# A change to a kernel

A Trainium2 kernel in raw Bass. Each change is traced through the code before it is run; then its result is given, and at the end why.

## The inputs

From the reference program:

~~~python
D_MODEL = 1024
BATCH = 1
SEQ = 256
DEPTH = 2
DEC_BATCH = 8
DEC_SEQ = 4
PAST_LEN = 1024
PAGE_SIZE = 128
HEAD_DIM = 64
N_HEADS = D_MODEL // HEAD_DIM
H_SB = N_HEADS // 2
H_MOBA = N_HEADS - H_SB
MOBA_BLOCK = 256
MOBA_TOPK = 3
NSA_HQ = N_HEADS
NSA_HKV = 4
NSA_GROUP = NSA_HQ // NSA_HKV
CMP_BLOCK = 32
CMP_STRIDE = 16
CMP_HIDDEN = 256
SLC_BLOCK = 64
SLC_TOPK = 16
WINDOW = 512
D_FF = ((8 * D_MODEL + 3 * 256 - 1) // (3 * 256)) * 256
ROPE_THETA = 10000.0
NORM_EPS = 1e-6
SB_QBLOCK = 128
GATHER_QBLOCK = 16
N_EVEN = (DEPTH + 1) // 2
N_ODD = DEPTH // 2
EVEN_IN = 3 * N_HEADS * HEAD_DIM
ODD_IN = NSA_HQ * HEAD_DIM + 6 * NSA_HKV * HEAD_DIM + 3 * NSA_HQ
NEG_BIG = -1e30
FORCE_SCORE = 1e9
kernel_name = 'hybrid_stickbreak_moba_nsa_step'
_drawn_inputs = setup_inputs
def setup_inputs(seed: int = 0) -> dict:
    key = jax.random.key(seed)
    ks = jax.random.split(key, 24)
    n_pages = PAST_LEN // PAGE_SIZE
    n_pool = (5 * DEC_BATCH * n_pages + 3) // 4
    win_eff = min(WINDOW, PAST_LEN)
    f32 = jnp.float32
    def nrm(k, shape, scale=1.0):
        return jax.random.normal(k, shape, f32) * scale
    def gain(k, shape):
        return 1.0 + 0.02 * jax.random.normal(k, shape, f32)
    page_table = jax.random.permutation(ks[0], n_pool)[:DEC_BATCH * n_pages].reshape(DEC_BATCH, n_pages).astype(jnp.int32)
    return {
        'x_prompt': nrm(ks[1], (BATCH, SEQ, D_MODEL)),
        'x_sample': nrm(ks[2], (DEC_BATCH, DEC_SEQ, D_MODEL)),
        'cache_kv0': nrm(ks[3], (N_EVEN, n_pool, PAGE_SIZE, 2, N_HEADS, HEAD_DIM)),
        'cache_kv1': nrm(ks[4], (N_ODD, n_pool, PAGE_SIZE, 4, NSA_HKV, HEAD_DIM)),
        'state_win': nrm(ks[5], (N_ODD, DEC_BATCH, win_eff, 2, NSA_HKV, HEAD_DIM)),
        'page_table': page_table,
        'g_mix0': gain(ks[6], (N_EVEN, D_MODEL)),
        'w_in0': nrm(ks[7], (N_EVEN, D_MODEL, EVEN_IN), D_MODEL ** -0.5),
        'g_q0': gain(ks[8], (N_EVEN, HEAD_DIM)),
        'g_k0': gain(ks[9], (N_EVEN, HEAD_DIM)),
        'w_out0': nrm(ks[10], (N_EVEN, N_HEADS * HEAD_DIM, D_MODEL), (N_HEADS * HEAD_DIM) ** -0.5),
        'g_mix1': gain(ks[11], (N_ODD, D_MODEL)),
        'w_in1': nrm(ks[12], (N_ODD, D_MODEL, ODD_IN), D_MODEL ** -0.5),
        'g_q1': gain(ks[13], (N_ODD, HEAD_DIM)),
        'g_k1': gain(ks[14], (N_ODD, 3, HEAD_DIM)),
        'cmp_pe': nrm(ks[15], (N_ODD, 2, CMP_BLOCK, HEAD_DIM), 0.1),
        'cmp_w1': nrm(ks[16], (N_ODD, 2, CMP_BLOCK * HEAD_DIM, CMP_HIDDEN), (CMP_BLOCK * HEAD_DIM) ** -0.5),
        'cmp_w2': nrm(ks[17], (N_ODD, 2, CMP_HIDDEN, HEAD_DIM), CMP_HIDDEN ** -0.5),
        'w_out1': nrm(ks[18], (N_ODD, NSA_HQ * HEAD_DIM, D_MODEL), (NSA_HQ * HEAD_DIM) ** -0.5),
        'g_ffn': gain(ks[19], (DEPTH, D_MODEL)),
        'w_gu': nrm(ks[20], (DEPTH, D_MODEL, 2 * D_FF), D_MODEL ** -0.5),
        'w_down': nrm(ks[21], (DEPTH, D_FF, D_MODEL), D_FF ** -0.5),
    }
def setup_inputs(seed=0):
    import zlib
    import numpy as np
    out = dict(_drawn_inputs(seed))
    spreads = {}
    factors = {'g_mix0': 2.722,
     'g_q0': 8.0,
     'g_k0': 5.224,
     'g_mix1': 2.819,
     'g_q1': 8.0,
     'g_k1': 4.141,
     'g_ffn': 2.985,
     'cmp_pe': 4.449}
    for name, (base, spread) in spreads.items():
        noise = np.random.default_rng([zlib.crc32(name.encode()), seed]).standard_normal(out[name].shape)
        drawn = base * np.exp(spread * noise) if base else spread * noise
        out[name] = __import__('jax').numpy.asarray(drawn.astype(out[name].dtype))
    for name, factor in factors.items():
        out[name] = (out[name] * factor).astype(out[name].dtype)
    return out
~~~

## The kernel

This version passes the check below. Parts that the changes do not touch are left out, as marked.

~~~python
from contextlib import ExitStack
import concourse.bass as bass
from concourse import mybir
import numpy as np
F32 = mybir.dt.float32
I32 = mybir.dt.int32
ALU = mybir.AluOpType
ACT = mybir.ActivationFunctionType
AX = mybir.AxisListType.X
P = 128
D = 1024
KD = D // P
TP, NB, NQ = 256, 8, 4
TS = NB * NQ
T = TP + TS
PAST, PAGE = 1024, 128
NPG = PAST // PAGE
HD, NH, NKV = 64, 16, 4
DFF = 2816
FT = DFF // P
# ... lines 21 to 30 left out
SC = HD ** -0.5
NEG = -1e30
WT = (P, P, TS)
SLOTS = 3
SLOTW = 4096
PCMP_BANKS = (0, 1, 6, 7)
GU_FIRST, GU_BODY = 2, SLOTS
SP_ITS = (FT // 2 - SLOTS) // SLOTS
# ... lines 39 to 44 stand in the diff
    c["mean"] = np.full((P, P), 1.0 / D)
    r = np.arange(P)
    same = (r[:, None] // 16 == r[None, :] // 16) & (r[:, None] % 4 == r[None, :] % 4)
    c["group"] = same * 1.0
    q = r[:, None]
    k = np.arange(P)[None, :]
    diag = np.where(k <= q, 0.0, NEG)
# ... lines 52 to 65 left out
    for name, per in (("0", 32), ("1", 64)):
        ok, past = [], []
        for g in range(NB * per // P):
            b = g * (P // per) + q // per
            ok.append((tok // NQ == b) & (tok % NQ <= q % NQ))
            past.append((tok // NQ == b) & (tok % NQ < q % NQ))
# ... lines 72 to 79 left out
    at, off = 0, {}
    for name, a in c.items():
        off[name] = (at, a.shape[1])
        at += a.shape[1]
    return np.ascontiguousarray(np.concatenate(list(c.values()), 1).astype(np.float32)), off
def trunk(nc, off, x_prompt, x_sample, cache_kv0, cache_kv1, state_win, page_table, w_in0, w_out0, w_in1, w_out1,
# ... lines 86 to 88 left out
    with ctx:
        def sb(name, cols, dt=F32, rows=P):
            return ctx.enter_context(nc.sbuf_tensor(name, [rows, cols], dt))
        def sem(name):
            return ctx.enter_context(nc.semaphore(name))
        hT = sb("hT", KD * T)[:].rearrange("p (k t) -> p k t", t=T)
        xT = sb("xT", KD * T)[:].rearrange("p (k t) -> p k t", t=T)
        oT = xT
        ring = sb("ring", SLOTS * SLOTW)[:].rearrange("p (s n) -> p s n", s=SLOTS)
        proj_t = sb("proj", 3 * N0)
        proj = proj_t[:].rearrange("p (t n) -> p t n", t=3)
# ... lines 100 to 103 left out
        qT = sb("qT", KD * T)[:].rearrange("p (k t) -> p k t", t=T)
        kT = sb("kT", KD * T)[:].rearrange("p (k t) -> p k t", t=T)
        x2T, sqT = qT, kT
        big = sb("big", 2 * 8 * 512)
        KT = big[:].rearrange("p (b i n) -> p b i n", b=2, i=8)
        actT = big[:, 0:FT * T].rearrange("p (f t) -> p f t", t=T)
        KC = big[:].rearrange("p (b i o n) -> p b i o n", b=2, i=8, o=8)
        XTp = big[:, 0:8 * P].rearrange("p (i o n) -> p i o n", i=8, o=8)
        PTp = big[:, 2048:4096].rearrange("p (b n) -> p b n", b=2)
        R = sb("rows", 4 * RW)[:].rearrange("p (r n) -> p r n", r=4)
        pq = sb("pq", 2944)
        qb0 = pq[:, 0:2048].rearrange("p (b i c) -> p b i c", b=NB, i=8)
        PT0 = pq[:, 0:2304].rearrange("p (y c n) -> p y c n", y=2, c=9)
        qb1 = pq[:, 0:1024].rearrange("p (b i c) -> p b i c", b=NB, i=2)
# ... lines 118 to 123 stand in the diff
        kcp = sb("kcp", NKV * NCP)[:].rearrange("p (h n) -> p h n", h=NKV)
        vcp = sb("vcp", KVW)
        w2 = sb("w2", 4 * HD)[:].rearrange("p (k h n) -> p k h n", k=2, h=2)
        ct = sb("ct", sum(n for _, n in off.values()))
        gc = sb("gc", 4 * KD)
        gr = sb("gr", 6 * HD)
        pec = sb("pec", 32)
        cb = sb("cb", 4)
        rt = sb("rt", 3)
        rst = R[:, 3, 0:T]
        smp_t = sb("smp", 2 * P)
        smp = smp_t[:].rearrange("p (b n) -> p b n", b=2)
        pages = sb("pages", NB * NPG, I32, 1)
# ... lines 137 to 142 left out
        ps = [ctx.enter_context(nc.psum_tensor(f"ps{i}", [P, 512], F32)) for i in range(8)]
# ... lines 144 to 148 left out
        def rep(ap, axis, n):
            a = ap.unsqueeze(axis)
            shape = list(a.shape)
            shape[axis] = n
            return a.broadcast_to(shape)
        s_page, s_x, s_first, s_const, s_kv, s_out, s_w1 = (sem(n) for n in ("s_page", "s_x", "s_first", "s_const", "s_kv", "s_out", "s_w1"))
        s_slot = [sem(f"s_slot{i}") for i in range(SLOTS)]
        s_half = [sem(f"s_half{i}") for i in range(SLOTS)]
        x_t, x_e, y_t, y_e = sem("x_turned"), sem("x_kept"), sem("y_turned"), sem("y_kept")
        n_sq = [sem(f"squares{i}") for i in range(4)]
        n_ps = [sem(f"meansq{i}") for i in range(4)]
        n_rc = [sem(f"recip{i}") for i in range(4)]
        n_rs = [sem(f"rstd{i}") for i in range(4)]
        n_x = [sem(f"normed{i}") for i in range(4)]
        L2 = range(2)
        in_p, in_e, in_q = ([sem(f"{n}{i}") for i in L2] for n in ("in_done", "in_kept", "in_sample_kept"))
        q_rc, q_rs, q_d = [sem(f"qk_recip{i}") for i in L2], [sem(f"qk_rstd{i}") for i in L2], [sem(f"roped{i}") for i in L2]
        t_p, t_e = [sem(f"qk_turned{i}") for i in L2], [sem(f"qk_kept{i}") for i in L2]
        a_s, a_g, a_m = [sem(f"pscores{i}") for i in L2], sem("psigmoids"), [sem(f"pmax{i}") for i in L2]
        a_e, a_w, a_t = [sem(f"pexp{i}") for i in L2], [sem(f"pweights{i}") for i in L2], [sem(f"pturned{i}") for i in L2]
        a_te, a_pv, a_oe = [sem(f"pkept{i}") for i in L2], [sem(f"pvdone{i}") for i in L2], [sem(f"pokept{i}") for i in L2]
        qb_z, qb_d = [sem(f"qb_zero{i}") for i in L2], [sem(f"qb_ready{i}") for i in L2]
        k_p, k_a, k_d = ([sem(f"{n}{i}") for i in range(3)] for n in ("k_turned", "k_kept_act", "k_kept_dve"))
        k_s, k_n = [sem(f"dscores{i}") for i in L2], [sem(f"dnew{i}") for i in L2]
        r_sg, r_ps = sem("dsigmoids"), [sem(f"scores_read{i}") for i in L2]
        r_m, r_e = [sem(f"dmax{i}") for i in L2], [sem(f"dexp{i}") for i in L2]
        r_w, r_t, r_te = [sem(f"dweights{i}") for i in L2], [sem(f"dturned{i}") for i in L2], [sem(f"dkept{i}") for i in L2]
        v_c, v_x = [sem(f"pv_chunk{i}") for i in L2], [sem(f"heads_picked{i}") for i in L2]
        v_t, v_e = [sem(f"o_turned{i}") for i in L2], [sem(f"o_kept{i}") for i in L2]
        i_m, i_e, i_w, i_p = sem("cmp_max"), sem("cmp_exp"), sem("cmp_probs"), sem("importance")
        i_r = sem("importance_read")
        c_b, c_be, c_h, c_he, c_w, c_we = (sem(n) for n in ("cmp_bias", "cmp_bias_kept", "cmp_hidden", "cmp_silu", "cmp_out", "cmp_kept"))
        p_h, p_he, p_w, p_we = (sem(n) for n in ("pcmp_hidden", "pcmp_silu", "pcmp_out", "pcmp_kept"))
        g_s, g_d, g_l, g_p = sem("gates_done"), sem("gates_stored"), sem("gates_rows"), sem("gates_prompt")
        o_p, o_e = [sem(f"out_done{i}") for i in L2], [sem(f"out_added{i}") for i in L2]
# ... lines 184 to 189 stand in the diff
        ROPED = ([(1, 512, 8, 0), (3, 1536, 8, 1)],
                 [(0, 0, 8, 2), (1, 512, 8, 2), (2, NQ1, 4, 3), (3, NQ1 + 2 * KVW, 4, 4), (4, NQ1 + 4 * KVW, 4, 5)])
        def full_chunks(l, pos):
            return sum(nin[l][n] == 512 for n in IN_ORDER[l][:pos + 1])
        w_in = [w_in0[0].rearrange("(k p) n -> p k n", p=P), w_in1[0].rearrange("(k p) n -> p k n", p=P)]
        w_out = [w_out0[0].rearrange("(k p) n -> p k n", p=P), w_out1[0].rearrange("(k p) n -> p k n", p=P)]
        w1_h = cmp_w1[0].rearrange("k (i p) n -> p k i n", p=P)
        plan = []
        for i, n in enumerate(IN_ORDER[0]):
            plan.append((("in", 0, n), in_p[0], 3 * (i + 1)))
        plan.insert(1, (("late",), None, 0))
        for cc in range(16):
            plan.append((("k0", cc), k_p[0], 8 * (cc + 1)))
            if cc in (2, 3):
                plan.append((("w1r", cc - 2), None, 0))
        steps, nc_steps = [], 0
        for bp in range(NB // 2):
            if bp % 2 == 0:
                steps.append(("turn", bp // 2))
            for quarter in range(4):
                steps.append(("v", bp, quarter))
                if 4 * bp + quarter >= 2:
                    for _ in range(4):
                        steps.append(("c", nc_steps))
                        nc_steps += 1
            steps.append(("pick", bp))
            if bp >= 1:
                steps.append(("back", bp - 1))
        steps += [("c", n) for n in range(nc_steps, 8 * (NB + 1))]
        steps.append(("back", 3))
        for step in steps:
            if step[0] == "v":
                plan.append((("v0", step[1], step[2]), v_c[0], 4 * step[1] + step[2] + 1))
            elif step[0] == "c" and step[1] % 8 == 0 and step[1] // 8 < NB:
                plan.append((("cmp", step[1] // 8), k_p[1], step[1] + 8))
        def ffn_plan(l):
            for n in range(2):
                plan.append((("out", l, n), o_p[l], 4 * (n + 1)))
# ... lines 228 to 234 stand in the diff
        for k in range(2):
            plan.append((("w1", k), p_h, 2 * (k + 1)))
        order = [("k1", 0), ("k1", 1)]
        for g in range(4):
            order += [("k1", 2 * g + 2)] if g < 3 else []
            order += [("v1", 2 * g - 2), ("v1", 2 * g - 1)] if g >= 1 else []
            order += [("k1", 2 * g + 3)] if g < 3 else []
        order += [("v1", 6), ("v1", 7)]
        for kind, b in order:
            plan.append(((kind, b),) + ((k_p[2], 6 * (b + 1)) if kind == "k1" else (v_c[1], 2 * (b // 2) + 2)))
        ffn_plan(1)
        place, landed, fill = {}, {}, [0] * SLOTS
        landed_half, fill_half = {}, [0] * SLOTS
        ringed = [e for e in plan if e[2]]
        def n_dmas(name):
            return {"k0": 4, "v0": 4, "gu": 2, "cmp": NPG, "k1": NPG // 2 + 1, "v1": NPG // 2 + 1}.get(name[0], 1)
        for i, e in enumerate(ringed):
            s = i % SLOTS
            fill[s] += 16 * n_dmas(e[0])
            place[e[0]], landed[e[0]] = s, fill[s]
            if e[0][0] in ("k1", "v1"):
                fill_half[s] += 16 * (NPG // 2)
                landed_half[e[0]] = fill_half[s]
        def take(eng, *name):
            s = place[name]
            eng.wait_ge(s_slot[s], landed[name])
# ... lines 261 to 266 stand in the diff
        def page_jobs1(slot, kind, b):
            c = cache_kv1[0].rearrange("g s kv h d -> g s kv (h d)")
            return [(slot[:, r * KVW:(r + 1) * KVW], (c, b, r, 2 + (kind == "v1"))) for r in range(NPG)]
        def kept_k1(eng, b, i):
            if b % 2 == 0 and i % 2 == 1:
                eng.wait_ge(k_d[2], 3 * (b // 2) + i // 2 + 1)
            else:
                eng.wait_ge(k_a[2], 9 * (b // 2) + (3 + i + 1 if b % 2 else i // 2 + 1))
        block = ctx.enter_context(nc.Block())
        @block.sync
        def _(sp):
            n_first = off["group"][0]
            sp.dma_start(ct[:, 0:n_first], consts[:, 0:n_first]).then_inc(s_first, 16)
            for t in range(2):
                sp.dma_start(proj[:, t, 0:D], x_prompt[0, t * P:(t + 1) * P, :]).then_inc(s_x, 16)
            sp.dma_start(proj[0:TS, 2, 0:D], x_sample.rearrange("b q d -> (b q) d")).then_inc(s_x, 16)
            sp.dma_start(gc[:], gcol).then_inc(s_first, 16)
            sp.dma_start(pages[:], page_table.rearrange("b n -> (b n)").unsqueeze(0)).then_inc(s_page, 16)
            def late_constants():
                sp.dma_start(ct[:, n_first:], consts[:, n_first:]).then_inc(s_const, 16)
                sp.dma_start(gr[:], grow).then_inc(s_const, 16)
                sp.dma_start(pec[:], pecol).then_inc(s_const, 16)
                sp.dma_start(w2[:, :, :, :], cmp_w2[0].rearrange("k (h p) n -> p k h n", p=P)).then_inc(s_const, 16)
            sp.wait_ge(s_page, 16)
            i = 0
            for name, _, _ in plan:
                kind = name[0]
                if kind == "gu" and SLOTS <= name[2] < SLOTS + SP_ITS * SLOTS:
                    l, n = name[1:]
                    if n == SLOTS:
                        w = w_gu[l].rearrange("(k p) n -> p k n", p=P)
                        with sp.Fori(0, SP_ITS) as it:
                            for m in range(SLOTS):
                                s = (i + m) % SLOTS
                                sp.wait_ge(u_p[l], 2 * SLOTS * it + 2 * (m + 1))
                                d = ring[:, s, :].rearrange("p (k n) -> p k n", k=8)
                                for j in range(2):
                                    sp.dma_start(d[:, :, j * 256:(j + 1) * 256],
                                                 w[:, :, bass.ds(SLOTS * 256 * it + (j * DFF + (SLOTS + m) * 256), 256)]
# ... lines 306 to 311 left out
                if kind == "w1r":
                    if name[1] == 0:
                        sp.wait_ge(t_p[0], 12)
                        sp.wait_ge(s_kv, 48)
                        for t in range(3):
                            sp.dma_start(proj[:, t, 0:8 * CH].rearrange("p (i n) -> p i n", n=CH),
                                         w1_h[:, t // 2, 8 * (t % 2):8 * (t % 2) + 8, :]).then_inc(s_w1, 16)
                    else:
                        sp.wait_ge(a_pv[0], NH)
                        for t in range(2):
                            sp.dma_start(proj[:, t, 8 * CH:12 * CH].rearrange("p (i n) -> p i n", n=CH),
# ... lines 323 to 330 stand in the diff
                if kind == "in":
                    l, n = name[1:]
                    w = nin[l][n]
                    jobs = [(slot[:, 0:8 * w].rearrange("p (k n) -> p k n", k=8), w_in[l][:, :, n * 512:n * 512 + w])]
                elif kind == "out":
                    l, n = name[1:]
                    jobs = [(slot.rearrange("p (k n) -> p k n", k=8), w_out[l][:, :, n * 512:(n + 1) * 512])]
                elif kind == "gu":
# ... lines 339 to 343 left out
                elif kind == "down":
# ... lines 345 to 348 left out
                elif kind in ("k0", "v0"):
# ... lines 350 to 357 left out
                elif kind == "cmp":
                    c = cache_kv1[0].rearrange("g s (two kv) h d -> g s two (kv h d)", two=2)
                    jobs = [(slot[:, r * 512:(r + 1) * 512], (c, name[1], r, 0)) for r in range(NPG)]
                elif kind in ("k1", "v1"):
                    b, v = name[1], int(kind == "v1")
                    jobs = page_jobs1(slot, kind, b)[:NPG // 2]
                    jobs.append((slot[:, NPG * KVW:(NPG + NWB) * KVW].rearrange("p (r n) -> p r n", r=NWB),
# ... lines 365 to 368 left out
                for dst, src in jobs:
                    if isinstance(src, tuple):
                        c, b, pg, part = src
                        src = c[page(sp, b, pg), :, part, :].rearrange("g s n -> (g s) n")
                    sp.dma_start(dst, src).then_inc(s_slot[s], 16)
        @block.tensor
        def _(pe):
            mm = nc.tensor.matmul
# ... lines 377 to 386 left out
            def mean_rows(i):
                pe.wait_ge(n_sq[i], KD)
# ... lines 389 to 395 left out
            def mean_cols(i):
                pe.wait_ge(n_sq[i], KD)
# ... lines 398 to 400 left out
            def project_in(l):
                for i, n in enumerate(IN_ORDER[l]):
                    w = nin[l][n]
                    src = take(pe, "in", l, n)[:, 0:8 * w].rearrange("p (k n) -> p k n", k=8)
# ... lines 405 to 424 left out
            def turn_qk(l, lo, hi):
# ... lines 426 to 438 left out
                if hi < 11 or l == 0:
                    pe.wait_ge(t_e[l], hi)
            def prompt0():
                def scores(h):
# ... lines 443 to 449 left out
                    mm(ps[h % 2][:, P:3 * P], q[:, P:2 * P], k[:, 0:2 * P], start=True, stop=True).then_inc(a_s[0], 1)
# ... lines 451 to 457 left out
                def values(h):
# ... lines 459 to 464 left out
                    mm(o[:, P:2 * P], proj[:, 1, v:v + HD], PTp[:, h % 2, 256:384], start=False, stop=True).then_inc(a_pv[0], 1)
# ... lines 466 to 474 left out
            def decode_k0():
                pe.wait_ge(qb_d[0], 1)
                for cc in range(17):
                    if cc < 16:
                        src = take(pe, "k0", cc)
# ... lines 480 to 517 left out
            def turn_weights0(g):
                pe.wait_ge(r_w[0], 2 * (g + 1))
                for i in range(6):
# ... lines 521 to 524 left out
                    for c in range(c0, min(c0 + 4, 9)):
                        w = P if c < 8 else TS
                        last = turn(ps[7][0:w, (c - c0) * P:(c - c0 + 1) * P], R[:, 3 * y, c * P:c * P + w])
                    last.then_inc(r_t[0], 1)
                pe.wait_ge(r_te[0], 6 * (g + 1))
            def values0(bp, quarter):
                if quarter == 0 and bp >= 1:
                    pe.wait_ge(v_x[0], bp)
                src = take(pe, "v0", bp, quarter)
                for r in range(2):
                    c = quarter * 2 + r
                    for b2 in range(2):
                        q = 32 * (2 * (bp % 2) + b2)
                        for y in range(2):
                            lo = b2 * 64 + y * 32
                            a = (b2 * 2 + r) * D + y * 512
                            last = mm(ps[5][lo:lo + 32, :], PT0[:, y, c, q:q + 32], src[:, a:a + 512], start=c == 0, stop=False)
                if quarter == 3:
                    for b2 in range(2):
                        q = 32 * (2 * (bp % 2) + b2)
                        for y in range(2):
                            lo = b2 * 64 + y * 32
                            last = mm(ps[5][lo:lo + 32, :], PT0[0:TS, y, 8, q:q + 32],
                                      proj[0:TS, 2, 2 * D + y * 512:2 * D + (y + 1) * 512], start=False, stop=True)
                last.then_inc(v_c[0], 1)
            def project_out(l):
                for n in range(2):
                    src = take(pe, "out", l, n).rearrange("p (k n) -> p k n", k=8)
                    for j in range(4):
# ... lines 554 to 556 left out
                        for k in range(KD):
                            last = mm(ps[4 + j][:, 0:T], src[:, k, j * P:(j + 1) * P], oT[:, k, :], start=k == 0, stop=k == KD - 1)
                        last.then_inc(o_p[l], 1)
            def ffn(l):
                def gate_up(n, it=0):
                    slot = place[("gu", l, n)]
                    pe.wait_ge(s_slot[slot], 32 * it + landed[("gu", l, n)])
                    src = ring[:, slot, :].rearrange("p (k n) -> p k n", k=8)
                    for j in range(2):
                        f = 2 * n + j
                        if f >= 3:
                            pe.wait_ge(u_u[l], 2 * GU_BODY * it + f - 2)
                        for y in range(2):
                            for k in range(KD):
                                if f == 0 and y == 0:
                                    pe.wait_ge(n_x[2 * l + 1], k + 1)
                                last = mm(ps[2 * (f % 3) + y][:, 0:T], src[:, k, y * 256 + j * P:y * 256 + (j + 1) * P],
                                          x2T[:, k, :], start=k == 0, stop=k == KD - 1)
                        last.then_inc(u_p[l], 1)
                        if f == 0:
                            mean_cols(2 * l + 1)
                for n in range(GU_FIRST):
                    gate_up(n)
# ... lines 580 to 595 stand in the diff
                if b >= 1:
                    pe.wait_ge(c_we, 2 * b)
                for par in range(2):
                    for kp in range(2):
                        for hf in range(2):
                            h = 2 * kp + par
                            last = mm(ps[6][par * 64:par * 64 + 64, kp * NCS:(kp + 1) * NCS], w2[:, 0, hf, :],
                                      hid[:, hf, h * NCS:(h + 1) * NCS], start=hf == 0, stop=hf == 1)
                last.then_inc(c_w, 1)
            def second_v(b):
                pe.wait_ge(c_he, 4 * b + 4)
                pe.wait_ge(c_we, 2 * b + 1)
                for h in range(NKV):
                    for hf in range(2):
                        last = mm(ps[6][0:NCS, P + h * HD:P + (h + 1) * HD], hid[:, hf, h * NCS:(h + 1) * NCS], w2[:, 1, hf, :],
# ... lines 611 to 613 left out
            def compress(n):
                bb, i = n // 8, n % 8
                if n == 0:
# ... lines 617 to 619 left out
                    for j in range(4):
                        last = mm(ps[0][:, j:j + 1], pew[:, j * P:(j + 1) * P], C("mean", 0, 1), start=True, stop=True)
                    last.then_inc(c_b, 1)
                    pe.wait_ge(c_be, 1)
                if bb < NB:
                    if i == 0:
                        cmp_src[0] = take(pe, "cmp", bb)
# ... lines 627 to 634 left out
                if bb >= 1:
# ... lines 636 to 643 left out
                    for o in range(8 * (i % 2), 8 * (i % 2) + 8):
                        last = mm(ps[j % 2][:, 0:NKV * NCS], w1r(j // 2, o)[:, (j % 2) * P:(j % 2 + 1) * P],
# ... lines 646 to 655 left out
            def compress_prompt():
                for k in range(2):
# ... lines 658 to 660 left out
                    src = take(pe, "w1", k).rearrange("p (i n) -> p i n", i=16)
# ... lines 662 to 726 left out
            def compressed_and_new(g):
                if g >= 1:
                    pe.wait_ge(r_ps[1], g)
                for b2 in range(2):
                    b, lo = 2 * g + b2, 64 * b2
# ... lines 732 to 754 left out
            def importance(g):
# ... lines 756 to 758 left out
                mm(ps[4][:, 0:64], C("group"), R[:, 2, (g % 2) * 256:(g % 2) * 256 + 64], start=True, stop=True).then_inc(i_p, 1)
            def turn_weights1(g):
# ... lines 761 to 763 left out
                for i in range(4):
# ... lines 765 to 767 left out
                    if i < 3:
                        for c in range(4):
                            j = 4 * i + c
                            src = R[:, 0, j * P:(j + 1) * P] if j < 8 else R[:, 1, (j - 8) * P:(j - 7) * P]
                            last = turn(bank[:, c * P:(c + 1) * P], src)
                    else:
                        turn(bank[0:TS, 0:P], R[:, 0, PAST:PAST + TS])
                        turn(bank[0:TS, P:2 * P], R[:, 1, WIN:WIN + TS])
                        a = (g % 2) * 256 + 128
                        last = turn(bank[0:NCS, 2 * P:3 * P], R[:, 2, a:a + NCS])
                    last.then_inc(r_t[1], 1)
            def values1(g):
# ... lines 780 to 782 left out
                src = [take(pe, "v1", 2 * g + b2) for b2 in range(2)]
                o = [ps[5][64 * b2:64 * b2 + 64, 0:KVW] for b2 in range(2)]
                for j in range(12):
                    for b2 in range(2):
                        mm(o[b2], PT1[:, j, 64 * b2:64 * b2 + 64], src[b2][:, j * KVW:(j + 1) * KVW], start=j == 0, stop=False)
                for br in range(2):
                    v = NQ1 + (3 + 2 * br) * KVW
                    for b2 in range(2):
                        mm(o[b2], PT1[0:TS, 12 + br, 64 * b2:64 * b2 + 64], proj[0:TS, 2, v:v + KVW], start=False, stop=False)
                for b2 in range(2):
                    mm(o[b2], PT1[0:NCS, 14, 64 * b2:64 * b2 + 64], vc[0:NCS, 2 * g + b2, :],
# ... lines 794 to 801 left out
            for step in steps:
                if step[0] == "turn":
                    turn_weights0(step[1])
                elif step[0] == "v":
                    values0(*step[1:])
                elif step[0] == "back":
                    turn_o(0, step[1])
                elif step[0] == "c":
                    compress(step[1])
            pe.wait_ge(a_oe[0], 8)
            pe.wait_ge(v_e[0], 4)
# ... lines 813 to 819 stand in the diff
            turn_qk(1, 0, 6)
            pe.wait_ge(q_d[1], 9)
            turn_qk(1, 6, 8)
            compress_prompt()
            prompt1()
            pe.wait_ge(a_oe[1], 8)
            pe.wait_ge(qb_d[1], 1)
            compressed_and_new(0)
            for b in range(2):
                src = take(pe, "k1", b)
                for i in range(6):
                    turn_k1(src, b, i)
            importance(0)
            for g in range(4):
                if g < 3:
                    src = take(pe, "k1", 2 * g + 2)
                for i in range(6):
                    scores_k1(g, i)
                    if g < 3:
                        if g >= 1 and i == 0:
                            pe.wait_ge(r_te[1], 4 * g)
                        turn_k1(src, 2 * g + 2, i)
                if g >= 1:
                    values1(g - 1)
                if g < 3:
                    compressed_and_new(g + 1)
                    src = take(pe, "k1", 2 * g + 3)
                    for i in range(6):
                        turn_k1(src, 2 * g + 3, i)
# ... lines 849 to 858 left out
            pe.wait_ge(d_e[1], KD)
            for t in range(3):
                for j in range(2):
                    for i in range(4):
                        last = turn(ps[2 * t + j][0:WT[t], i * P:(i + 1) * P], hT[:, 4 * j + i, t * P:t * P + WT[t]])
                    last.then_inc(y_t, 1)
        @block.scalar
        def _(act):
# ... lines 867 to 869 left out
            for t in range(3):
                for j in range(2):
                    act.wait_ge(x_t, 2 * t + j + 1)
                    v = ps[2 * t + j][:, :].rearrange("p (i n) -> p i n", i=4)
                    copy(hT[:, 4 * j:4 * j + 4, t * P:t * P + WT[t]], v[:, :, 0:WT[t]]).then_inc(x_e, 1)
            def squares(i, ready):
                for k in range(KD):
                    act.wait_ge(ready, k + 1 if i else 6)
                    f(sqT[:, k, :], hT[:, k, :], ACT.Square).then_inc(n_sq[i], 1)
            def project_in(l):
# ... lines 880 to 890 left out
                for i, n in enumerate(IN_ORDER[l]):
                    w = nin[l][n]
                    b = (i % 2) * 3
                    for t in range(2):
                        act.wait_ge(in_p[l], 3 * i + t + 1)
                        f(proj[:, t, n * 512:n * 512 + w], ps[b + t][:, 0:w], ACT.Copy, scale=rt[:, t:t + 1]).then_inc(in_e[l], 1)
                    act.wait_ge(in_p[l], 3 * i + 3)
                    if w == 512:
# ... lines 899 to 901 left out
                        f(smp[:, full % 2, :], ps[b + 2][:, 0:P], ACT.Copy, scale=rt[:, 2:3]).then_inc(in_e[l], 1)
                    else:
                        f(proj[0:TS, 2, n * 512:n * 512 + w], ps[b + 2][0:TS, 0:w], ACT.Copy, scale=rt[0:TS, 2:3]).then_inc(in_e[l], 1)
# ... lines 905 to 941 left out
            def prompt0():
                def probs(h):
                    b = h % 2
                    act.wait_ge(a_s[0], h + 1)
                    if h < 8:
# ... lines 947 to 949 left out
                        f(R[:, 1, b * 384:b * 384 + 384], ps[b][:, 0:384], ACT.Sigmoid, scale=-SC).then_inc(a_g, 1)
                    else:
                        act.wait_ge(a_m[0], h - 7)
                        for t, (lo, hi) in enumerate(((0, 128), (128, 384))):
                            last = f(R[:, 1, b * 384 + lo:b * 384 + hi], R[:, 0, b * 384 + lo:b * 384 + hi], ACT.Exp,
                                     scale=SC, bias=st[:, 8 * b + 2 + t:8 * b + 3 + t], accum_out=st[:, 8 * b + 4 + t:8 * b + 5 + t])
# ... lines 956 to 1012 left out
            def ffn(l):
                act.wait_ge(n_rc[2 * l + 1], 1)
                f(rst, R[:, 3, T:2 * T], ACT.Sqrt).then_inc(n_rs[2 * l + 1], 1)
                def silu(j, it=0):
                    a = (j % 2) * T
                    act.wait_ge(u_g[l], 2 * it + j + 1)
                    if j >= 2:
                        act.wait_ge(u_e[l], 2 * it + j - 1)
                    f(R[:, 1, a:a + T], R[:, 0, a:a + T], ACT.Silu).then_inc(u_a[l], 1)
# ... lines 1022 to 1143 left out
            for t in range(3):
                for j in range(2):
                    act.wait_ge(y_t, 2 * t + j + 1)
                    if t == 0 and j == 0:
                        act.wait_ge(s_kv, 48 + 16 * 5 + 16 * NB)
                    copy(proj[0:WT[t], t, j * 512:(j + 1) * 512], ps[2 * t + j][0:WT[t], :]).then_inc(y_e, 1)
        @block.vector
        def _(dve):
            v = nc.vector
            chained = [0]
            def link(ins):
                chained[0] += 1
                ins.then_inc(ch, 1)
                dve.wait_ge(ch, chained[0])
            tt, ts = v.tensor_tensor, v.tensor_scalar
# ... lines 1159 to 1162 left out
            def norm_cols(i):
                dve.wait_ge(n_ps[i], 1)
                link(ts(R[:, 3, T:2 * T], ps[7][:, 0:T], EPS, None, ALU.add))
                v.reciprocal(R[:, 3, T:2 * T], R[:, 3, T:2 * T]).then_inc(n_rc[i], 1)
                dve.wait_ge(n_rs[i], 1)
            def norm_rope(l):
                A, B = R[:, 0, 0:512], R[:, 1, 0:512]
                h0 = 0
                for gi, (n, c, H, g) in enumerate(ROPED[l]):
# ... lines 1172 to 1187 left out
                    for t in range(3):
# ... lines 1189 to 1198 left out
                        tt(X, a, b, ALU.add).then_inc(q_d[l], 1)
                        dve.wait_ge(q_d[l], 3 * gi + t + 1)
                    h0 += H
            def prompt0():
# ... lines 1203 to 1209 left out
                def first(h):
# ... lines 1211 to 1218 left out
                def second(h):
                    b, S, K, W, E = views(h)
                    if h < 8:
# ... lines 1222 to 1234 left out
                        tt(W[:, 128:384], S[:, 128:384], E[:, 130:386], ALU.mult).then_inc(a_w[0], 1)
# ... lines 1236 to 1253 left out
            def drop_least(vals, n, neg):
                link(v.tensor_reduce(st[:, 42:43], vals, AX, ALU.min))
                link(v.scalar_tensor_tensor(st[:, 60:60 + n], vals, st[:, 42:43], C("rank", 0, n), ALU.is_le, ALU.mult))
                link(v.reduce_max(st[:, 43:44], st[:, 60:60 + n], AX))
                link(ts(neg, st[:, 60:60 + n], st[:, 43:44], NEG, ALU.is_ge, ALU.mult))
            def rows0(g):
                dve.wait_ge(k_s[0], 64 * (g + 1))
                dve.wait_ge(k_n[0], g + 1)
                S, E = R[:, 3, :], R[:, 2, :]
                for j in range(2):
                    last = v.reduce_sum(st[:, 48 + 2 * j:50 + 2 * j], ps[2 + j][:, :].rearrange("p (n k) -> p n k", n=2), AX)
                link(last)
# ... lines 1266 to 1268 left out
                for j in range(4):
                    ts(S[:, j * 256:(j + 1) * 256], ps[2 + j // 2][:, (j % 2) * 256:(j % 2 + 1) * 256], st[:, 76 + j:77 + j],
                       None, ALU.add)
                dve.wait_ge(r_sg, g + 1)
                tt(S[:, PAST:PAST + TS], ps[4][:, 32:64], C("newneg0", g * TS, (g + 1) * TS), ALU.add).then_inc(r_ps[0], 1)
                dve.wait_ge(r_ps[0], g + 1)
                link(v.reduce_max(st[:, 44:45], S[:, 0:PAST + TS], AX))
                ts(st[:, 40:41], st[:, 44:45], -SC, None, ALU.mult).then_inc(r_m[0], 1)
                G, K = R[:, 0, :], R[:, 1, :]
                n = PAST + TS
                v.memset(E[:, n:n + 1], 1.0)
                link(tt(K[:, PAST:n], K[:, PAST:n], C("newnot", g * TS, (g + 1) * TS), ALU.max))
                v.tensor_tensor_scan(E[:, 0:n][:, ::-1], K[:, 0:n][:, ::-1], zero.broadcast_to([P, n]), 1.0, ALU.mult, ALU.max)
                link(tt(G[:, PAST:n], G[:, PAST:n], C("newpast", g * TS, (g + 1) * TS), ALU.mult))
                tt(G[:, 0:n], G[:, 0:n], E[:, 1:n + 1], ALU.mult).then_inc(r_w[0], 1)
                dve.wait_ge(r_e[0], g + 1)
                link(v.reciprocal(st[:, 45:46], st[:, 41:42]))
                ts(S[:, 0:n], S[:, 0:n], st[:, 45:46], None, ALU.mult).then_inc(r_w[0], 1)
            def pick(l, i):
# ... lines 1288 to 1291 left out
                A = R[:, 2, 512:512 + H * HD]
                link(tt(A.rearrange("p (h d) -> p h d", h=H), ps[5][:, 0:H * HD].rearrange("p (h d) -> p h d", h=H),
                        rep(C(f"head{l}"), 2, HD), ALU.mult))
                v.reduce_sum(osm[:, i % 2, :], A.rearrange("p (h d) -> p d h", h=H), AX).then_inc(v_x[l], 1)
            def project_out(l):
                for i in range(KD):
                    dve.wait_ge(o_p[l], i + 1)
                    tt(hT[:, i, :], hT[:, i, :], ps[4 + i % 4][:, 0:T], ALU.add).then_inc(o_e[l], 1)
            def ffn(l):
                norm_cols(2 * l + 1)
                def scale(j, it=0):
                    a, more = (j % 2) * T, 2 * GU_BODY * it
                    dve.wait_ge(u_p[l], more + j + 1)
                    if j >= 2:
                        dve.wait_ge(u_a[l], more + j - 1)
                        dve.wait_ge(u_e[l], more + j - 1)
                    tt(R[:, 0, a:a + T], ps[2 * (j % 3)][:, 0:T], rst, ALU.mult).then_inc(u_g[l], 1)
# ... lines 1309 to 1321 stand in the diff
                    dve.wait_ge(c_b, 1)
                    ts(cb[:, :], ps[0][:, 0:4], float(D), None, ALU.mult).then_inc(c_be, 1)
                if bb < NB and i < 4:
                    dve.wait_ge(k_p[1], 8 * bb + 2 * i + 2)
                    if bb >= 2:
                        dve.wait_ge(c_h, 4 * (bb - 1))
                    x = ps[3][:, :].rearrange("p (n o r) -> p o n r", o=8, r=2)
# ... lines 1329 to 1336 left out
                last_step = n == 8 * (NB + 1) - 1
# ... lines 1338 to 1341 left out
            def prompt1():
# ... lines 1343 to 1346 left out
                for t in range(2):
                    gv = gates[:, t, :].rearrange("p (h r) -> p h r", r=3)
                    for j, br in enumerate(GATE_ORDER):
# ... lines 1350 to 1353 left out
                link(last)
                def views(h):
                    W, b = R[:, h % 3, :], 24 * (h % 3)
# ... lines 1357 to 1359 left out
                def first(h):
# ... lines 1361 to 1365 left out
                    tt(W[:, 0:384], A[:, 0:384], C("causal"), ALU.add)
                    tt(W[:, 384:768], B[:, 0:384], C("causal"), ALU.add)
                    link(tt(W[:, 768:798], A[:, 384:414], C("cmpcausal"), ALU.add))
                    for x, lo, hi, step in parts:
                        last = v.reduce_max(st[:, b + lo:b + hi:step], x, AX)
                    link(last)
                    ts(st[:, b + 6:b + 12], st[:, b:b + 6], -SC, None, ALU.mult).then_inc(a_m[1], 1)
                def second(h):
# ... lines 1374 to 1414 left out
            def rows1(g):
# ... lines 1416 to 1426 left out
                tt(W[:, WIN:WIN + TS], ps[3][:, 96:128], new, ALU.add).then_inc(r_ps[1], 1)
# ... lines 1428 to 1438 left out
            for k in range(KD):
                ts(xT[:, k, :], hT[:, k, :], gc[:, k:k + 1], None, ALU.mult).then_inc(n_x[0], 1)
# ... lines 1441 to 1475 left out
        def _(pool):
            flat_state = state_win[0].rearrange("b w two h d -> b w (two h d)")
            flat_win = win_sample[0].rearrange("b w two h d -> b w (two h d)")
            pool.memset(pq[:], 0.0).then_inc(qb_z[0], 1)
# ... lines 1480 to 1493 left out
            def gate_up(l):
                with pool.Fori(0, FT // 2) as it:
                    for j in range(2):
                        a = j * T
                        pool.wait_ge(u_a[l], 2 * it + j + 1)
                        pool.wait_ge(u_u[l], 2 * it + j + 1)
                        nc.gpsimd.tensor_tensor(big[:, bass.ds(2 * T * it + a, T)], R[:, 1, a:a + T], R[:, 2, a:a + T],
                                                ALU.mult).then_inc(u_e[l], 1)
# ... lines 1502 to 1506 left out
            for t in range(2):
                pool.dma_start(kv[t], proj[:, t, D:N0]).then_inc(s_kv, 16)
            pool.dma_start(kv0_sample[0].rearrange("b q two h d -> (b q) (two h d)"), proj[0:TS, 2, D:N0]).then_inc(s_kv, 16)
# ... lines 1510 to 1522 left out
            for i in range(16):
                for k in range(2):
# ... lines 1525 to 1532 left out
                    nc.gpsimd.tensor_tensor(acc, acc, smp_t[:, 0:CH], ALU.add).then_inc(c_a if (i, k) == (15, 1) else pch, 1)
# ... lines 1534 to 1537 left out
            nc.gpsimd.memset(pq[:, 0:1024], 0.0).then_inc(qb_z[1], 1)
# ... lines 1539 to 1542 left out
            for t in range(2):
                rows = slice(t * P, (t + 1) * P)
                pool.dma_start(kv1_prompt[0, 0, rows].rearrange("p k h d -> p (k h d)"), proj[:, t, NQ1:NQ1 + 4 * KVW]).then_inc(s_kv, 16)
                pool.dma_start(win_prompt[0, 0, rows].rearrange("p k h d -> p (k h d)"), proj[:, t, NQ1 + 4 * KVW:NQ1 + 6 * KVW]).then_inc(s_kv, 16)
            pool.dma_start(kv1_sample[0].rearrange("b q k h d -> (b q) (k h d)"), proj[0:TS, 2, NQ1:NQ1 + 4 * KVW]).then_inc(s_kv, 16)
            for b in range(NB):
                pool.dma_start(flat_win[b, WIN - NQ:WIN, :], proj[b * NQ:(b + 1) * NQ, 2, NQ1 + 4 * KVW:NQ1 + 6 * KVW]).then_inc(s_kv, 16)
# ... lines 1550 to 1553 left out
            pool.wait_ge(g_d, 16 * NB)
# ... lines 1555 to 1566 left out
            for i, (name, _, _) in enumerate(ringed):
                if name[0] not in ("k1", "v1"):
                    continue
                _, freed, value = ringed[i - SLOTS]
                pool.wait_ge(freed, value)
                for dst, (c, b, pg, part) in page_jobs1(ring[:, i % SLOTS, :], *name)[NPG // 2:]:
                    pool.dma_start(dst, c[page(pool, b, pg), :, part, :].rearrange("g s n -> (g s) n")).then_inc(s_half[i % SLOTS], 16)
# ... lines 1574 to 1581 left out
            pool.wait_ge(s_out, 16 * (NB + 3))
            pool.wait_ge(s_kv, 48 + 16 * 5 + 16 * NB)
# ... lines 1584 to 1587 left out
def kernel(**inputs):
# ... lines 1589 to 1600 left out
    args = [nc.dram_tensor("in_" + n, a.shape, mybir.dt.from_np(a.dtype), kind="ExternalInput").ap() for n, a in arrays.items()]
    args += [nc.dram_tensor(f"out_{i}", s, F32, kind="ExternalOutput").ap() for i, s in enumerate(_OUTS)]
    args.append(nc.dram_tensor("gate_scratch", (NB, NH, NQ, 3), F32, kind="Internal").ap())
# ... lines 1604 to 1606 left out
~~~

## The check

Each version is built for the chip and then run in the instruction-level simulator with its race detector on. The run must end, and the outputs must be finite and agree with the reference within bounds. A version can fail by a data race, a semaphore race, a deadlock, NaN or inf, wrong values, a read of memory that it has not written, or a refusal by the build. The simulator fills memory that was never written with NaN and refuses most reads of bytes that still belong to an earlier tile.

## Change 1, to the kernel above

~~~diff
--- before.py
+++ after.py
@@ -39,6 +39,9 @@
 GU_ITS = (FT // 2 - GU_FIRST) // GU_BODY
 RW = 1060
 GATE_ORDER = (1, 2, 0)
+DOWN_ORDER = ((1, 5, 2, 3, 7, 6, 4), (1, 2, 4, 5, 6, 7, 3), (1, 2, 4, 5, 6, 7, 3), (1, 2, 5, 6, 7, 3, 4))
+DOWN_SUMS = {5: 0, 6: 1, 7: 2, 3: 3}
+HK, HT = FT // 2, T // 2
 def constants():
     c = {}
     c["ident"] = np.eye(P)
@@ -118,6 +121,9 @@
         PT1 = pq[:, 1024:2944].rearrange("p (j n) -> p j n", j=15)
         pew = pq[:, 2304:2304 + 2 * CH]
         hid = pq[:, 2304:2304 + 2 * 252].rearrange("p (j n) -> p j n", j=2)
+        dsum = proj_t[:, 0:4 * HK * P].rearrange("p (i k n) -> p i k n", i=4, k=HK)
+        tsum = [big[:, FT * T:FT * T + HK * HT], proj_t[:, 5632:5632 + HK * HT], pq[:, 0:HK * HT], proj_t[:, 7216:7216 + HK * HT]]
+        tsum = [x.rearrange("p (k n) -> p k n", k=HK) for x in tsum]
         hidp = pq[:, 2304:2304 + 4 * 60].rearrange("p (j n) -> p j n", j=4)
         kc = sb("kc", NB * 2 * NCS)[:].rearrange("p (b i n) -> p b i n", b=NB, i=2)
         vc = sb("vc", NB * KVW)[:].rearrange("p (b n) -> p b n", b=NB)
@@ -184,6 +190,7 @@
         u_p, u_g, u_u, u_a, u_e = ([sem(f"{n}{i}") for i in L2] for n in ("gu_done", "g_scaled", "u_scaled", "silu_done", "act_kept"))
         c_a = sem("pe_times_w1")
         d_p, d_e = [sem(f"down_done{i}") for i in L2], [sem(f"down_added{i}") for i in L2]
+        d_w, d_x = [sem(f"down_weights_summed{i}") for i in L2], [sem(f"act_summed{i}") for i in L2]
         ch, pch = sem("vector_chain"), sem("pool_chain")
         nin = [[min(512, n - c) for c in range(0, n, 512)] for n in (N0, N1)]
         IN_ORDER = ([1, 3, 0, 2, 4, 5], [0, 1, 2, 3, 5, 4])
@@ -228,7 +235,9 @@
             for n in range(FT // 2):
                 plan.append((("gu", l, n), u_p[l], 2 * (n + 1)))
             for n in range(8):
-                plan.append((("down", l, n), d_p[l], n + 1))
+                last = (1, 2)[n % 2], (1, 4)[n % 2]
+                done = max(DOWN_ORDER[n // 2].index(x) for x in last) + 1
+                plan.append((("down", l, n), d_p[l], 7 * (n // 2) + done))
         ffn_plan(0)
         for i, n in enumerate(IN_ORDER[1]):
             plan.append((("in", 1, n), in_p[1], 3 * (i + 1)))
@@ -261,6 +270,17 @@
             if name in landed_half:
                 eng.wait_ge(s_half[s], landed_half[name])
             return ring[:, s, :]
+        def down_weights(eng, l, cg):
+            s = [take(eng, "down", l, 2 * cg + kh)[:, 0:HK * 256].rearrange("p (k n) -> p k n", k=HK) for kh in range(2)]
+            q = {(j, kh): s[kh][:, :, j * P:(j + 1) * P] for j in range(2) for kh in range(2)}
+            return {1: q[0, 0], 2: q[0, 1], 4: q[1, 1], 0: q[1, 0],
+                    5: dsum[:, 0], 6: dsum[:, 1], 7: dsum[:, 2], 3: dsum[:, 3]}
+        def down_out(cg):
+            b = ((2, 3, 6), (4, 5, 7))[cg % 2]
+            at = {1: (0, 0), 6: (0, 1), 7: (0, 2), 2: (1, 0), 3: (1, 1), 4: (2, 0), 5: (2, 1)}
+            out = {x: ps[b[i]][:, n * HT:(n + 1) * HT] for x, (i, n) in at.items()}
+            out["first"], out["second"] = ps[b[1]][:, 0:T], ps[b[2]][:, 0:T]
+            return out
         def page(eng, b, pg):
             return bass.ds(eng.value_load(pages[0:1, b * NPG + pg:b * NPG + pg + 1], min_val=0,
                                           max_val=cache_kv0.shape[1] - 1), 1)
@@ -323,8 +343,10 @@
                                          w1_h[:, 1, 8 + 4 * t:12 + 4 * t, :]).then_inc(s_w1, 16)
                     continue
                 if i >= SLOTS:
-                    _, freed, value = ringed[i - SLOTS]
+                    before, freed, value = ringed[i - SLOTS]
                     sp.wait_ge(freed, value)
+                    if before[0] == "down":
+                        sp.wait_ge(d_w[before[1]], 4 * (before[2] // 2 + 1))
                 s = i % SLOTS
                 slot = ring[:, s, :]
                 i += 1
@@ -580,16 +602,29 @@
                 with pe.Fori(0, GU_ITS) as it:
                     for n in range(GU_FIRST, GU_FIRST + GU_BODY):
                         gate_up(n, it)
-                pe.wait_ge(u_e[l], FT)
-                for n in range(8):
-                    cg, kh = n // 2, n % 2
-                    src = take(pe, "down", l, n)[:, 0:11 * 256].rearrange("p (k n) -> p k n", k=11)
-                    if cg >= 2 and kh == 0:
-                        pe.wait_ge(d_e[l], 2 * (cg - 1))
-                    for j in range(2):
-                        for k in range(11):
-                            last = mm(ps[(cg % 2) * 2 + j][:, 0:T], src[:, k, j * P:(j + 1) * P], actT[:, kh * 11 + k, :],
-                                      start=kh == 0 and k == 0, stop=kh == 1 and k == 10)
+                for cg in range(4):
+                    down(l, cg)
+            def down(l, cg):
+                lhs, out = down_weights(pe, l, cg), down_out(cg)
+                act = [[actT[:, kh * HK:(kh + 1) * HK, t * HT:(t + 1) * HT] for t in range(2)] for kh in range(2)]
+                rhs = {1: act[0][0], 2: act[1][0], 3: act[1][1], 4: tsum[3], 5: tsum[0], 6: tsum[1], 7: tsum[2]}
+                need_t = {5: 1, 7: 6, 6: 6, 4: 7}
+                if cg == 0:
+                    pe.wait_ge(u_u[l], 20)
+                    pe.wait_ge(u_e[l], HK)
+                elif cg == 1:
+                    pe.wait_ge(u_u[l], FT)
+                else:
+                    pe.wait_ge(d_e[l], 2 * (cg - 1))
+                for x in DOWN_ORDER[cg]:
+                    if x in DOWN_SUMS:
+                        pe.wait_ge(d_w[l], 4 * cg + DOWN_SUMS[x] + 1)
+                    if x in need_t and cg == 0:
+                        pe.wait_ge(d_x[l], need_t[x])
+                    for k in range(HK):
+                        if cg == 0 and x == 2 and k == HK - 1:
+                            pe.wait_ge(u_e[l], FT)
+                        last = mm(out[x], lhs[x][:, k, :], rhs[x][:, k, :], start=k == 0, stop=k == HK - 1)
                     last.then_inc(d_p[l], 1)
             def second_k(b):
                 pe.wait_ge(c_he, 4 * b + 2)
@@ -813,7 +848,7 @@
             pe.wait_ge(c_we, 2 * NB)
             project_out(0)
             ffn(0)
-            pe.wait_ge(d_e[0], 5)
+            pe.wait_ge(d_e[0], 6)
             project_in(1)
             pe.wait_ge(in_e[1], 3 * len(nin[1]))
             pe.wait_ge(q_d[1], 6)
@@ -1309,13 +1344,67 @@
                     tt(R[:, 2, a:a + T], ps[2 * (j % 3) + 1][:, 0:T], rst, ALU.mult).then_inc(u_u[l], 1)
                 for j in range(2 * GU_FIRST):
                     scale(j)
-                with dve.Fori(0, GU_ITS) as it:
+                with dve.Fori(0, GU_ITS - 1) as it:
                     for j in range(2 * GU_FIRST, 2 * (GU_FIRST + GU_BODY)):
                         scale(j, it)
-                for i in range(KD):
-                    cg, j = i // 2, i % 2
-                    dve.wait_ge(d_p[l], 2 * (cg + 1))
-                    tt(hT[:, i, :], hT[:, i, :], ps[(cg % 2) * 2 + j][:, 0:T], ALU.add).then_inc(d_e[l], 1)
+                act = [[actT[:, kh * HK:(kh + 1) * HK, t * HT:(t + 1) * HT] for t in range(2)] for kh in range(2)]
+                def sum_act(lo, hi):
+                    a = [[x[:, lo:hi, :] for x in row] for row in act]
+                    t = [x[:, lo:hi, :] for x in tsum]
+                    dve.wait_ge(u_e[l], HK + hi)
+                    tt(t[2], a[1][1], a[0][1], ALU.subtract).then_inc(d_x[l], 1)
+                    tt(t[1], a[1][1], t[0], ALU.subtract).then_inc(d_x[l], 1)
+                    dve.wait_ge(d_x[l], 3 if lo == 0 else 6)
+                    tt(t[3], a[1][0], t[1], ALU.subtract).then_inc(d_x[l], 1)
+                def sum_weights(cg):
+                    w = down_weights(dve, l, cg)
+                    ops = ((5, w[0], w[4], ALU.add), (6, w[5], w[1], ALU.subtract), (7, w[1], w[0], ALU.subtract),
+                           (3, w[2], w[6], ALU.subtract))
+                    for n, (x, a, b, op) in enumerate(ops):
+                        if cg >= 1:
+                            dve.wait_ge(d_p[l], 7 * (cg - 1) + DOWN_ORDER[cg - 1].index(x) + 1)
+                        if x in (6, 3):
+                            dve.wait_ge(d_w[l], 4 * cg + n - (0 if x == 6 else 1))
+                        tt(w[x], a, b, op).then_inc(d_w[l], 1)
+                def add_down(cg):
+                    m, order = down_out(cg), DOWN_ORDER[cg]
+                    u2, u3, u4 = (R[:, r, 576:576 + HT] for r in range(3))
+                    h = [hT[:, 2 * cg + j, :] for j in range(2)]
+                    def after(*xs):
+                        dve.wait_ge(d_p[l], 7 * cg + max(order.index(x) for x in xs) + 1)
+                    after(1)
+                    v.tensor_copy(u2, m[1])
+                    link(tt(h[0][:, 0:HT], h[0][:, 0:HT], m[1], ALU.add))
+                    after(6)
+                    link(tt(u2, u2, m[6], ALU.add))
+                    after(5)
+                    tt(u4, u2, m[5], ALU.add)
+                    after(7)
+                    link(tt(u3, u2, m[7], ALU.add))
+                    tt(h[0][:, HT:T], h[0][:, HT:T], u4, ALU.add)
+                    h1 = h[1].rearrange("p (t n) -> p t n", t=2)
+                    link(tt(h1, h1, rep(u3, 1, 2), ALU.add))
+                    after(2, 3)
+                    tt(h[0], h[0], m["first"], ALU.add).then_inc(d_e[l], 1)
+                    after(4)
+                    tt(h[1], h[1], m["second"], ALU.add).then_inc(d_e[l], 1)
+                for j in range(16, FT):
+                    scale(j)
+                    if j == 17:
+                        dve.wait_ge(u_e[l], HK)
+                        if l == 1:
+                            dve.wait_ge(s_kv, 48 + 16 * 5 + 16 * NB)
+                        tt(tsum[0], act[0][1], act[0][0], ALU.subtract).then_inc(d_x[l], 1)
+                        dve.wait_ge(d_x[l], 1)
+                    elif j == 19:
+                        sum_act(0, 7)
+                    elif j == 20:
+                        sum_weights(0)
+                sum_act(7, HK)
+                for cg in range(4):
+                    if cg < 3:
+                        sum_weights(cg + 1)
+                    add_down(cg)
             def compress(n):
                 bb, i = n // 8, n % 8
                 if n == 0:
~~~

### Trace

1. The hunks in order.
 - Constants: `DOWN_ORDER`, `DOWN_SUMS`, `HK = 11`, `HT = 144`.
 - Views: `dsum` on `proj_t[0:5632]`; four `tsum` areas of 1584 columns on `big`, `proj_t`, `pq` and `proj_t`.
 - Semaphores `d_w`, `d_x`, two each.
 - Plan: "down" entries are freed by a product count on `d_p`, and SP also waits on `d_w`.
 - Helpers: `down_weights`; `down_out` on banks (2,3,6) or (4,5,7).
 - PE: the wait for `u_e >= FT` and the 8-trip loop go; `down` with seven products per column group comes in.
 - PE before `project_in(1)`: `d_e[0]` 5 becomes 6.
 - DVE: the loop has `GU_ITS - 1` trips, then explicit `scale(16..21)`, `sum_act`, `sum_weights`, `add_down`.

2. Is the algebra right? Call the weights q00, q01, q10, q11 (j, kh). Then w5 = q10+q11, w6 = w5-q00, w7 = q00-q10, w3 = q01-w6. Activations: t0 = a01-a00, t1 = a11-t0, t2 = a11-a01, t3 = a10-t1. `add_down` forms u2 = P1+P6, u3 = u2+P7, u4 = u2+P5. Output 0 gets P1+P2 and u4+P3; output 1 gets u3+P4 and u3+P5. This is the seven-product Winograd form with the sign of t3 folded in, and it is correct.

3. Do the views fit? `big`: 6336+1584 = 7920 of 8192. `proj_t`: 7216+1584 = 8800 of 9216. `pq`: 1584 of 2944. The `R` columns 576 to 719 lie past the 2T = 576 that the gate stage uses. All are in bounds. DVE operands pair at most one PSUM input with an SBUF input, so the operands are legal.

4. Do the DVE trips add up? `GU_ITS` = (11-2)//3 = 3. `range(4)` gives j 0..3, two trips of six give 4..15, and the explicit ones give 16..21, 22 in all. The explicit calls use `it=0`, so `u_p >= j+1` is the absolute count. Correct.

5. Are `d_x` counts right? t0 makes 1; `sum_act(0,7)` makes 2, 3, 4; `sum_act(7,11)` makes 5, 6, 7. The inner waits of 3 and 6 cover t1 before t3. PE needs 1, 6, 6, 7 for products 5, 7, 6, 4. These agree.

6. Are ring slots released safely? For cg 0, half 0 is freed at product 1 and half 1 at product 4 (`d_p` 7). SP adds `d_w >= 4*(cg+1)`, which covers the DVE reads. `dsum` rewrites wait for the previous group's product with the same index. No cycle shows: `sum_weights(1)` needs cg 0 products, which need only `sum_weights(0)` and `sum_act`.

7. Are the output banks free at cg 0? Gate pair f=19 used banks 2 and 3, and `u_u >= 20` covers its reads. Later f=20 and f=21 use banks 4, 5 and 0, 1. For cg 1, `u_u >= 22` covers 4 and 5. Groups 2 and 3 wait for `d_e` 2 and 4. Reuse across groups is ordered.

8. Is every `actT` column written before cg 0 reads it? Pool writes column block f and raises `u_e` to f+1. Product 1 reads f 0..10 after `pe.wait_ge(u_e[l], HK)` = 11, which is covered. Product 2 has `rhs` = `act[1][0]`, so step k reads f = 11+k. The only direct guard is `if cg == 0 and x == 2 and k == HK - 1: pe.wait_ge(u_e[l], FT)`, placed before k=10 (f=21). Steps k = 0..9 read f = 11..20 and need `u_e` up to 21 before that guard.

9. Does something indirect supply it? Product 5 precedes product 2 and waits for `d_w >= 1` and `d_x >= 1`. The first `d_w` comes from `sum_weights(0)`, called after `scale(20)` and before `scale(21)`. What DVE has waited on by then: `sum_act(0, 7)` gives `u_e >= 11+7 = 18`; `scale(20)` gives `dve.wait_ge(u_e[l], more + j - 1)` = 19. So `u_e >= 19` is inherited, meaning f = 0..18 are written. The last gate-up on PE, f=21, waits for `u_u >= 19`, which says nothing of Pool's product for f = 19 and 20; `u_u >= 20` at the head of `down` likewise says nothing of it.

10. Therefore k=8 reads f=19 (needs 20) and k=9 reads f=20 (needs 21) with no wait. Pool's `tensor_tensor` into `big[:, 2*T*it + a]` for f=19 and f=20 is on another engine, and the engines run unsynchronised except through semaphores, as the Trainium skill's "The Big Picture" states. Product timing may keep the values right, since product 5 is eleven matmuls long, but no increment and wait connects these pairs. In layer 1 the same two pairs are open.

11. Do reads and writes share a bank? In `down_out`, products 1, 6 and 7 sit in bank b[0], and 4 and 5 in b[2]. At cg 3 the order is (1,2,5,6,7,3,4) and no `sum_weights` follows. `add_down(3)` does `after(6)` then reads `m[6]` in bank 4, while PE goes straight on to product 7 in bank 4. Nothing makes PE wait. The Trainium skill's "PSUM — Partial Sum Buffer" says a TensorE write and a VectorE read on one bank and quadrant collide even at disjoint columns. Likewise at cg 0 `m[5]` is read after `d_p` 6 at least, and product 4 in the same bank 6 is not ordered with it. At cg 1 and 2 the preceding `sum_weights` waits for product 3, the last one, so they are closed.

12. What of `pq`? `tsum[2]` occupies `pq[:, 0:1584]`, and Pool runs `nc.gpsimd.memset(pq[:, 0:1024], 0.0)` for layer 1's `qb1`. Its place relative to layer 0's `gate_up` and its waits are in omitted lines, and the diff adds no Pool wait. Left open; it can only add a fault.

13. `proj_t` at layer 1: DVE waits for `s_kv` 48+80+128 before writing `tsum[0]`, and `tsum[1]`, `tsum[3]`, `dsum` follow on the same queue. At layer 0 the first three stores (48) were awaited by SP before `w1r`. ACT's final copies into `proj` follow PE's `y_t`, after `d_e`. `project_in(1)` starts with banks 0..2 after `d_e` 6, past `add_down(2)`. Closed as printed.

14. Weighing: the unordered reads of `actT` blocks 19 and 20 are met first and hold on every schedule for a detector that follows waits. The bank overlap in `add_down(3)` is of the same class and comes later. Values are likely right and no deadlock appears. The forecast is a data race.

Verdict before the run: it fails with a data race (chance of passing: 7 in 100).

### Result

The version failed with a data race.

~~~text
RaceCondition: Single-core race (core 0)
READ(big) without proper synchronization with prior op WRITE(big) which is Pool instruction #147, but this READ is only synchronized with Pool instructions through #146.
Prior Instruction I-13970 :  PL TensorTensor out=[dt.float32@big_set:R[Pool_tmp_13975][[8192, 128], [1, 288]]] in=[dt.float32@rows_set+1348:[[4240, 128], [1, 288]], dt.float32@rows_set+2408:[[4240, 128], [1, 288]]] op=AluOpType.mult  update:S[act_kept0]++1
Current Instruction I-7775 :  PE Matmult out=[dt.float32@ps3_set:[[512, 128], [1, 144]]] in=[dt.float32@big_set+5472:[[8192, 128], [1, 144]], dt.float32@ring_set+2048:[[12288, 128], [1, 128]]] start_tensor_calc=False stop_tensor_calc=False tile_size=(128, 128) tile_position=(0, 0) 
~~~

## Trying a fix

Steps 8 to 10 found this: `big_set+5472` is 19 * 288, block f = 19, read by product 2 at k = 8 into `ps3_set`; Pool #147 writes it, and PE is ordered only through #146, f = 18. Step 11's bank overlaps in `add_down(0)` and `add_down(3)` are mended too.

~~~diff
--- before.py
+++ after.py
@@ -623,6 +623,6 @@
                         pe.wait_ge(d_x[l], need_t[x])
                     for k in range(HK):
-                        if cg == 0 and x == 2 and k == HK - 1:
-                            pe.wait_ge(u_e[l], FT)
+                        if cg == 0 and x == 2:
+                            pe.wait_ge(u_e[l], HK + k + 1)
                         last = mm(out[x], lhs[x][:, k, :], rhs[x][:, k, :], start=k == 0, stop=k == HK - 1)
                     last.then_inc(d_p[l], 1)
@@ -1373,5 +1373,5 @@
                     def after(*xs):
                         dve.wait_ge(d_p[l], 7 * cg + max(order.index(x) for x in xs) + 1)
-                    after(1)
+                    after(*order)
                     v.tensor_copy(u2, m[1])
                     link(tt(h[0][:, 0:HT], h[0][:, 0:HT], m[1], ALU.add))
~~~

Step k of product 2 now waits for `u_e` = 12 + k, the count Pool reaches on writing f = 11 + k, so f = 19 and 20 are covered and k = 10 still waits for 22. `scale(21)` needs no product, so no cycle arises. `add_down` waits for its group's seven products; these need only `sum_weights` and `sum_act` calls placed earlier. The remaining risk is Pool's `memset` of `pq` against `tsum[2]`, whose waits are not printed. Chance of passing: 85 in 100.

The patched version passed the check.

The pass confirms both edits together: neither was tested alone, the bank edit drew no message, and the patched version was not run on a chip. It cures the fault. Waits for k = 0 to 7 repeat what `u_e` 19 already gave; `after(*order)` gives up overlap of `add_down` with products in groups 0 and 3. The forecast's "only" is false: groups 2 and 3 also need `pe.wait_ge(d_e[l], 2 * (cg - 1))`, raised by earlier `add_down` calls. Waiting for 21 at k = 0, with the old wait for 22 kept at k = 10, would also order these reads.

## Why change 1 failed

The deciding rule, from the message and the Trainium skill's "The Big Picture", is that engines order each other only through semaphores. Before the change, `pe.wait_ge(u_e[l], FT)` stood before every down matmul, so each block read had a completed increment behind it. A chip could read stale block 19 if Pool lagged; how often is not run.

The trace in hindsight. Steps 8 to 10 decided it. The message confirms the pair at k = 8; the pair at k = 9 follows by the same arithmetic and was not reported.

Step 11's second fault stands in the failing code, by the bank rule given there: reads of `m[1]` and `m[6]` beside later products in bank 4 at group 3, and `m[5]` beside product 4 in bank 6 at group 0. Step 11 missed one more pair at group 3: `m[5]` is read in bank 7 once `after(6)` and `after(5)` have passed, which is the group's fourth product, while product 4 writes the same bank as the seventh. No run reported it. The patched version removes it: DVE reads a group's banks only after all seven of its products.

Step 6's "only" is false: group 0's products also wait for `u_u` and `u_e`. Its finding of no cycle stands, since the gate stage that raises them waits for no down product.

Step 12 rested on left-out Pool lines; the pass suggests they are ordered. Step 13's closure of `project_in(1)` also leans on left-out lines.

To carry over. When a wait for a whole producer is split into partial waits inside a consumer's loop, list for each index the count it needs and the largest count already guaranteed, inherited ones included. A guard placed only at the last index leaves the ones before it to that inherited count.
